# A change to a kernel

A Trainium2 kernel in Tile for eight cores. Each change is traced through the code before it is run; then its result is given, and at the end why.

## The inputs

From the reference program:

~~~python
D_MODEL = 1024
BATCH = 1
SEQ = 512
DEPTH = 1
CHUNK = 64
Q_BLOCK = 128
N_META = 16
SB_HEADS = 8
SB_HEAD_DIM = 64
GLA_HEADS = 4
GLA_HEAD_DK = 128
GLA_HEAD_DV = 256
GATE_RANK = 16
GATE_TAU = 16.0
D_FF = 2816
CONV_W = 3
N_BRANCHES = 2
EPS = 1e-6
SB_WIDTH = SB_HEADS * SB_HEAD_DIM
GLA_K_WIDTH = GLA_HEADS * GLA_HEAD_DK
GLA_V_WIDTH = GLA_HEADS * GLA_HEAD_DV
IN_WIDTHS = (SB_WIDTH, SB_WIDTH, SB_WIDTH, GLA_K_WIDTH, GLA_K_WIDTH, GLA_V_WIDTH, GLA_V_WIDTH, GATE_RANK, N_BRANCHES * D_MODEL)
IN_TOTAL = 3 * SB_WIDTH + 2 * GLA_K_WIDTH + 2 * GLA_V_WIDTH + GATE_RANK + N_BRANCHES * D_MODEL
kernel_name = "hybrid_stickbreak_gla_convffn_block"
_drawn_inputs = setup_float32
def setup_float32(seed: int = 0) -> dict:
    key = jax.random.key(0)
    ks = jax.random.split(key, 20)
    f32 = jnp.float32
    def nrm(k, shape, scale):
        return jax.random.normal(k, shape, f32) * scale
    def gain(k, n):
        return 1.0 + 0.02 * jax.random.normal(k, (DEPTH, n), f32)
    return {
        "x": nrm(ks[0], (BATCH, SEQ, D_MODEL), 1.0),
        "meta_tokens": nrm(ks[1], (N_META, D_MODEL), 1.0),
        "norm_mix_pre": gain(ks[2], D_MODEL),
        "w_in": nrm(ks[3], (DEPTH, D_MODEL, IN_TOTAL), D_MODEL ** -0.5),
        "w_gk_up": nrm(ks[4], (DEPTH, GATE_RANK, GLA_K_WIDTH), GATE_RANK ** -0.5),
        "b_gk": nrm(ks[5], (DEPTH, GLA_K_WIDTH), 0.1),
        "gla_head_norm": gain(ks[6], GLA_HEAD_DV),
        "w_sb_out": nrm(ks[7], (DEPTH, SB_WIDTH, D_MODEL), SB_WIDTH ** -0.5),
        "w_gla_out": nrm(ks[8], (DEPTH, GLA_V_WIDTH, D_MODEL), GLA_V_WIDTH ** -0.5),
        "w_o": nrm(ks[9], (DEPTH, D_MODEL, D_MODEL), D_MODEL ** -0.5),
        "norm_mix_post": gain(ks[10], D_MODEL),
        "norm_ffn_pre": gain(ks[11], D_MODEL),
        "w_ffn_up": nrm(ks[12], (DEPTH, D_MODEL, D_FF), D_MODEL ** -0.5),
        "w_ffn_gate": nrm(ks[13], (DEPTH, D_MODEL, D_FF), D_MODEL ** -0.5),
        "conv_w": nrm(ks[14], (DEPTH, CONV_W, D_FF), CONV_W ** -0.5),
        "conv_b": nrm(ks[15], (DEPTH, D_FF), 0.02),
        "w_ffn_down": nrm(ks[16], (DEPTH, D_FF, D_MODEL), D_FF ** -0.5),
        "norm_ffn_post": gain(ks[17], D_MODEL),
    }
def setup_float32(seed=0):
    import zlib
    import numpy as np
    out = dict(_drawn_inputs(seed))
    spreads = {}
    factors = {'gla_head_norm': 4.892,
     'norm_mix_post': 3.547,
     'norm_ffn_pre': 3.407,
     'conv_b': 4.79,
     'norm_ffn_post': 4.973}
    for name, (base, spread) in spreads.items():
        noise = np.random.default_rng([zlib.crc32(name.encode()), seed]).standard_normal(out[name].shape)
        drawn = base * np.exp(spread * noise) if base else spread * noise
        out[name] = __import__('jax').numpy.asarray(drawn.astype(out[name].dtype))
    for name, factor in factors.items():
        out[name] = (out[name] * factor).astype(out[name].dtype)
    return out
def setup_inputs():
    return {k: jnp.asarray(v).astype(jnp.bfloat16) for k, v in setup_float32(0).items()}
~~~

## The kernel

This version passes the check below. Parts that the changes do not touch are left out, as marked.

~~~python
from concourse import mybir, bass
from concourse.masks import make_identity
F = mybir.ActivationFunctionType
A = mybir.AluOpType
G = [list(range(8))]
ALL = ("core_a", "core_b", "hbm")
def input_shard_spec():
    return {
        "w_gk_up": (None, None, ("core_a", "core_b")),
        "b_gk": (None, ("core_a", "core_b")),
        "gla_head_norm": (None, "hbm"),
        "w_ffn_up": (None, None, ALL),
        "w_ffn_gate": (None, None, ALL),
        "conv_w": (None, None, ALL),
        "conv_b": (None, ALL),
    }
def kernel(tc, ins, outs):
    nc = tc.nc
    bf = mybir.dt.bfloat16
    f32 = mybir.dt.float32
    V, S, P, T = nc.vector, nc.scalar, nc.gpsimd, nc.tensor
    out = outs[0]
    x = ins["x"]
    HALF = [(0, 272), (272, 256)]
    EPS = 1e-6
    with tc.sbuf_pool(name="sb", bufs=1) as pool, tc.psum_pool(name="ps", bufs=1) as psum, nc.allow_low_precision(reason="gates are sent as bf16"), tc.manual_schedule(engines={mybir.EngineType.PE, mybir.EngineType.Activation, mybir.EngineType.DVE}):
        def sb(shape, dt, name, tag=None):
            return pool.tile(shape, dt, name=name, tag=tag or name)
        def ps(tag, n, shape=None, dt=None):
            return psum.tile(shape or [128, 512], dt or f32, name=tag, tag=tag, bufs=n)
        LNEXP = "natural_log_exp_and_others"
# ... lines 32 to 38 left out
        epsc = sb([128, 1], f32, "epsc")
# ... lines 40 to 42 left out
        ident = sb([128, 128], bf, "ident")
        make_identity(nc, ident[:])
        def warm(n, cols=512):
            w = ps("p", 5)
            for _ in range(n):
                T.matmul(w[:, 0:cols], lhsT=ones[:], rhs=onef[:, 0:cols], start=True, stop=True)
# ... lines 49 to 52 left out
        P.affine_select(out=negtri[:], in_=negone[:], pattern=[[-1, 128]], compare_op=A.is_ge, fill=0.0, base=0, channel_multiplier=1)
        smask = sb([128, 128], bf, "smask")
        P.memset(smask[:], 0.0)
        P.affine_select(out=smask[:], in_=smask[:], pattern=[[1, 128]], compare_op=A.is_ge, fill=-1e30, base=-1, channel_multiplier=-1)
        cmask = sb([128, 128], bf, "cmask")
        P.affine_select(out=cmask[:], in_=ones[:], pattern=[[1, 128]], compare_op=A.is_ge, fill=0.0, base=0, channel_multiplier=-1)
        pairm = sb([128, 2, 64], f32, "pairm")
        for a in range(2):
            for b in range(2):
                P.tensor_copy(pairm[64 * a:64 * a + 64, b, :], ident[64 * a:64 * a + 64, 64 * a:64 * a + 64])
        xt = [sb([128, 1024], bf, f"x{j}") for j in range(5)]
        nc.sync.dma_start(out=xt[0][16:128, :], in_=x[0, 0:112, :])
        S.dma_start(out=xt[0][0:16, :], in_=ins["meta_tokens"][:, :])
        S.dma_start(out=xt[4][0:16, :], in_=x[0, 496:512, :])
        for j in range(1, 4):
            nc.sync.dma_start(out=xt[j][:], in_=x[0, 128 * j - 16:128 * j + 112, :])
        gprow = sb([8, 128], bf, "gprow")
        vrow = sb([18, 128], bf, "vrow")
        S.dma_start(out=gprow[:], in_=ins["norm_mix_pre"][0].rearrange("(k p) -> k p", p=128))
        S.dma_start(out=vrow[16:17, :], in_=ins["b_gk"][0:1, :])
        nc.sync.dma_start(out=vrow[17:18, :], in_=ins["gla_head_norm"][0:1, :])
        win = ins["w_in"]
        groups = [("q", 64 * pid, 64), ("k", 512 + 64 * pid, 64), ("glr", 4608, 16), ("v", 1024 + 64 * pid, 64),
                  ("gv", 2560 + 128 * pid, 128), ("gk", 2048 + 128 * hid, 128), ("gq", 1536 + 128 * hid, 128),
# ... lines 77 to 79 left out
        for nm, off, n in groups:
# ... lines 81 to 83 left out
        for nm, off, n in groups:
# ... lines 85 to 90 left out
        for nm, off, n in groups:
# ... lines 92 to 94 left out
                xo = sb([66, 1024], bf, "xo")
# ... lines 96 to 104 left out
        for w, nm in ((wsb, "w_sb_out"), (wgl, "w_gla_out"), (wo, "w_o")):
            for i in range(4 if nm == "w_sb_out" else 8):
                nc.sync.dma_start(out=w[:, i, :], in_=ins[nm][0, 128 * i:128 * i + 128, :])
        wup = sb([128, 8, 352], bf, "wup")
        wga = sb([128, 8, 352], bf, "wga")
        for w, nm in ((wup, "w_ffn_up"), (wga, "w_ffn_gate")):
            for i in range(4):
                nc.sync.dma_start(out=w[:, 2 * i:2 * i + 2, :], in_=ins[nm][0, 256 * i:256 * i + 256, :].rearrange("(k p) c -> p k c", p=128))
        MT = [(0, 128), (128, 128), (256, 96)]
        crow = sb([12, 128], bf, "crow")
        P.memset(crow[:], 0.0)
        for m, (m0, mn) in enumerate(MT):
            nc.sync.dma_start(out=crow[4 * m:4 * m + 3, 0:mn], in_=ins["conv_w"][0, :, m0:m0 + mn])
            nc.sync.dma_start(out=crow[4 * m + 3:4 * m + 4, 0:mn], in_=ins["conv_b"][0:1, m0:m0 + mn])
        cw = sb([128, 3, 4], f32, "cw")
        gfp = sb([128, 512], bf, "gfp")
        for hf in range(2):
            nc.sync.dma_start(out=gfp[64 * hf:64 * hf + 64, :], in_=ins["norm_ffn_post"][0:1, 512 * hf:512 * hf + 512].broadcast_to([64, 512]))
        wd = [[], [], []]
        wsrc = ins["w_ffn_down"][0].rearrange("(r q) c -> q r c", q=352)
        wd2tag = ["x0", "x1", "x2", "x3", "x4", "w_gq", "w_gk", "w_gr"]
        def load_wd(m, rows, first=None):
            m0, mn = MT[m]
            for r in rows:
                t = sb([128, 1024], bf, f"wd{m}_{r}", wd2tag[r] if m == 2 else None)
                wd[m].append(t)
                if first is not None and r == rows[0]:
                    first(t)
                for c in range(2):
                    nc.sync.dma_start(out=t[0:mn, 512 * c:512 * c + 512], in_=wsrc[m0:m0 + mn, r, 512 * c:512 * c + 512])
        load_wd(0, range(8))
        load_wd(1, range(5))
        pvc = ps("z", 3, [128, 512], bf)
        T.transpose(pvc[:, 0:8], gprow[:], ident[0:8, 0:8])
        g_pre = sb([128, 8], f32, "g_pre")
        hnT = sb([128, 8, 528], bf, "hnT")
# ... lines 141 to 144 left out
        COL = {0: 0, 4: 1, 1: 2, 2: 3, 3: 4}
        dgs = {}
        pts = {}
        def kn(j):
            return 128 if j < 4 else 16
        def sqA(j):
            S.activation(junk[:], xt[j][:], F.Square, accum_out=ssq[:, COL[j]:COL[j] + 1])
        def sqV(j):
            n = kn(j)
            V.scalar_tensor_tensor(junk2[0:n, :], xt[j][0:n, :], 1.0, xt[j][0:n, :], A.mult, A.mult, accum_out=ssq[0:n, COL[j]:COL[j] + 1])
        def rstd(a, b):
            S.activation(lg[:, a:b], ssq[:, a:b], F.Ln, scale=1.0 / 1024, bias=epsc[:])
            S.activation(rs[:, a:b], lg[:, a:b], F.Exp, scale=-0.5)
        def diag(j):
            n = kn(j)
            dgs[j] = sb([128, 128], bf, f"dg{j}")
            V.tensor_scalar(dgs[j][0:n, 0:n], ident[0:n, 0:n], rs[0:n, COL[j]:COL[j] + 1], None, A.mult)
        def tr(j):
            n = kn(j)
            pts[j] = []
            for hf in range(2):
                pt = ps("p", 5)
                pts[j].append(pt)
                for k in range(4):
                    T.matmul(pt[:, 128 * k:128 * k + n], lhsT=xt[j][0:n, 128 * (4 * hf + k):128 * (4 * hf + k) + 128], rhs=dgs[j][0:n, 0:n], start=True, stop=True)
        def evac(j, hf, eng):
            n = kn(j)
            pt = pts[j][hf]
            if eng is V:
                V.tensor_tensor(hnT[:, 4 * hf:4 * hf + 4, 128 * j:128 * j + n], pt[:].rearrange("p (k t) -> p k t", k=4)[:, :, 0:n],
                                g_pre[:, 4 * hf:4 * hf + 4].unsqueeze(2).broadcast_to([128, 4, n]), A.mult)
            else:
                for k in range(4):
                    S.activation(hnT[:, 4 * hf + k, 128 * j:128 * j + n], pt[:, 128 * k:128 * k + n], F.Identity, scale=g_pre[:, 4 * hf + k:4 * hf + k + 1])
# ... lines 179 to 181 left out
        V.tensor_copy(g_pre[:], pvc[:, 0:8])
# ... lines 183 to 213 left out
        HALFG = [(14, 258), (272, 256)]
        def proj(nm, hf, m=128, halves=HALF):
            t0, tn = halves[hf]
            pt = ps("p", 5)
            for k in range(8):
                T.matmul(pt[0:m, 0:tn], lhsT=wsl[nm][:, k, 0:m], rhs=hnT[:, k, t0:t0 + tn], start=(k == 0), stop=(k == 7))
            return pt, t0, tn
        qT = sb([64, 528], bf, "qT")
        kT = sb([64, 528], bf, "kT")
        for hf in range(2):
# ... lines 224 to 233 left out
        vcol = sb([128, 18], f32, "vcol")
        pvc = ps("z", 3, [128, 512], bf)
        T.transpose(pvc[:, 0:18], vrow[:], ident[0:18, 0:18])
        V.tensor_copy(vcol[:], pvc[:, 0:18])
        g_post, g_fpre, ghn = vcol[:, 0:8], vcol[:, 8:16], vcol[:, 17:18]
        nbgk = sb([128, 1], f32, "nbgk")
        V.tensor_scalar(nbgk[:], vcol[:, 16:17], -1.0, None, A.mult)
        vt = sb([128, 5, 192], bf, "vt")
        def vproj(js):
            pt = ps("p", 5)
            for u, j in enumerate(js):
                n = kn(j)
                for k in range(8):
                    T.matmul(pt[0:n, 192 * u:192 * u + 192], lhsT=hnT[:, k, 128 * j:128 * j + n], rhs=wsl["v"][:, k, :], start=(k == 0), stop=(k == 7))
            return pt, js
        def vevac(a):
            pt, js = a
            n = kn(js[0])
            V.tensor_copy(vt[0:n, js[0]:js[0] + len(js), :], pt[0:n, 0:192 * len(js)].rearrange("p (u c) -> p u c", u=len(js)))
        v01 = vproj((0, 1))
        sp = sb([128, 528], f32, "sp")
        for t0, tn in HALF:
# ... lines 256 to 260 left out
        ZP = [(0, 0, 512, 0, 0), (1, 128, 400, 1, 0), (0, 512, 16, 1, 400), (2, 256, 272, 2, 0), (3, 384, 144, 2, 272), (4, 512, 16, 2, 416)]
        BW = [512, 416, 416]
        spz = sb([128, 3, 512], bf, "spz")
        wz = sb([128, 3, 512], bf, "wz")
# ... lines 265 to 278 left out
        C = sb([128, 528], f32, "C")
# ... lines 280 to 284 left out
        D = sb([128, 528], f32, "D")
# ... lines 286 to 294 left out
        S.preload_act_table_set(LNEXP)
# ... lines 296 to 303 left out
        for hf in range(2):
            pt, t0, tn = proj("gk", hf)
            V.tensor_tensor(kt[:, t0:t0 + tn], pt[:, 0:tn], ek[:, t0:t0 + tn], A.mult)
        for b in range(3):
# ... lines 308 to 323 left out
        for hf in range(2):
# ... lines 325 to 327 left out
        grs = []
        def srmul(hf):
            pt, t0, tn = grs[hf]
            V.tensor_tensor(sr[:, t0:t0 + tn], sr[:, t0:t0 + tn], pt[:, 0:tn], A.mult)
        def sigm(name, pt, tn, outs_):
            e = sb([128, 272], f32, name)
            S.activation(e[:, 0:tn], pt[:, 0:tn], F.Exp, scale=-1.0)
            S.activation(e[:, 0:tn], e[:, 0:tn], F.Ln, bias=1.0)
            for o_, i_ in outs_(e):
                S.activation(o_, i_, F.Exp, scale=-1.0)
        for hf in range(2):
# ... lines 339 to 346 left out
        sbs = sb([128, 8, 66], bf, "sbs")
        po = [ps("z", 3) for _ in HALF]
        for hi_, (t0, tn) in enumerate(HALF):
# ... lines 350 to 356 left out
        pa = ps("p", 5)
        pa4 = ps("p", 5)
# ... lines 359 to 364 left out
        U = sb([128, 4, 128], f32, "U")
        Tb = sb([128, 4, 128], bf, "Tb")
        V.tensor_copy(U[:, 0, :], pb[:, 0:128])
        att = sb([128, 5, 128], bf, "att")
        srmul(0)
        for c in range(4):
# ... lines 371 to 373 left out
            if c == 2:
                V.tensor_tensor(att[:, 0:4, :], pa[:].rearrange("p (a b) -> p a b", a=4), cmask[:].unsqueeze(1).broadcast_to([128, 4, 128]), A.mult)
                V.tensor_tensor(att[0:16, 4, 0:16], pa4[0:16, 0:16], cmask[0:16, 0:16], A.mult)
        srmul(1)
        xoT = sb([128, 8, 66], bf, "xoT")
        pxo = ps("p", 5, [128, 8, 66], bf)
        for k in range(8):
            T.transpose(pxo[:, k, :], xo[:, 128 * k:128 * k + 128], ident[0:66, 0:66])
        V.tensor_copy(sbs[:, 0:4, 0:64], po[0][:, 16:272].rearrange("p (r t) -> p r t", r=4))
        V.tensor_copy(sbs[:, 4:8, 0:64], po[1][:, 0:256].rearrange("p (r t) -> p r t", r=4))
        V.tensor_copy(sbs[:, :, 64:66], po[0][:, 14:16].unsqueeze(1).broadcast_to([128, 8, 2]))
        grx = sb([128, 8, 132], bf, "grx")
        srx = sb([128, 8, 66], bf, "srx")
        orx = sb([128, 8, 66], bf, "orx")
        qs = sb([16, 8, 66], bf, "qs")
        qrx = sb([16, 8, 66], bf, "qrx")
        c16 = sb([16, 128], bf, "c16")
        P.memset(c16[:], 1.0 / 16)
        PAT = "R P S F -> S P R F"
        gts = sb([128, 8, 132], bf, "gts")
# ... lines 394 to 397 left out
        def gate(gi, nm, hf):
            pt, t0, tn = proj(nm, hf, halves=HALFG)
            def rest():
                g4 = gts[:, 4 * hf:4 * hf + 4, 66 * gi:66 * gi + 64]
                if hf == 0:
                    sigm(f"e{nm}0", pt, tn, lambda e: [(g4, e[:, 2:258].rearrange("p (r t) -> p r t", r=4)), (gts[:, :, 66 * gi + 64:66 * gi + 66], e[:, 0:2].unsqueeze(1).broadcast_to([128, 8, 2]))])
                else:
                    sigm(f"e{nm}1", pt, tn, lambda e: [(g4, e[:, 0:256].rearrange("p (r t) -> p r t", r=4))])
            return rest
        def omm(hf):
            t0, tn = HALF[hf]
            poo = ps("p", 5)
            poos[hf] = poo
            for st in range(2):
                for j in range(st, 5):
                    n = kn(j)
                    lo, hi = max(128 * j, t0), min(128 * j + n, t0 + tn)
                    if lo >= hi:
                        continue
                    if st == 0:
                        T.matmul(poo[:, lo - t0:hi - t0], lhsT=vt[0:n, j, 64:192], rhs=att[0:n, j, lo - 128 * j:hi - 128 * j], start=(lo == t0), stop=False, skip_group_check=True)
                    else:
                        T.matmul(poo[:, lo - t0:hi - t0], lhsT=Tb[:, j - 1, :], rhs=qt[:, lo:hi], start=False, stop=False, skip_group_check=True)
        def osquare(hf):
            t0, tn = HALF[hf]
            x0 = 14 if hf == 0 else 0
            S.activation(osq[:, t0 + x0:t0 + tn], poos[hf][:, x0:tn], F.Square)
        def oscale(hf):
            t0, tn = HALF[hf]
            x0 = 16 if hf == 0 else 0
            V.scalar_tensor_tensor(os_[:, 4 * hf:4 * hf + 4, 0:64], poos[hf][:, x0:x0 + 256].rearrange("p (r t) -> p r t", r=4), ghn, sr[:, t0 + x0:t0 + x0 + 256].rearrange("p (r t) -> p r t", r=4), A.mult, A.mult)
            if hf == 0:
                V.scalar_tensor_tensor(hal[:], poos[hf][:, 14:16], ghn, sr[:, 14:16], A.mult, A.mult)
                V.tensor_copy(os_[:, :, 64:66], hal[:].unsqueeze(1).broadcast_to([128, 8, 2]))
        def ossq(hf):
            t0, tn = HALF[hf]
            x0 = 14 if hf == 0 else 0
            pss = ps("z", 3)
            T.matmul(pss[0:16, x0:tn], lhsT=ones[:, 0:16], rhs=osq[:, t0 + x0:t0 + tn], start=True, stop=True)
            x0 = 16 if hf == 0 else 0
            if hf == 0:
                V.tensor_copy(qs[:, :, 64:66], pss[0:16, 14:16].unsqueeze(1).broadcast_to([16, 8, 2]))
            V.tensor_copy(qs[:, 4 * hf:4 * hf + 4, 0:64], pss[0:16, x0:x0 + 256].rearrange("p (r t) -> p r t", r=4))
        with tc.collective(replica_groups=G, shared_outs=[srx[:], orx[:], grx[:], qrx[:]], sems=4) as cc:
            cc.remote_dma_broadcast_einops(srx[:], sbs[:], remote_sem=cc.sems[0], rearrange=PAT)
            gsA = gate(0, "gs", 0)
            omm(0)
# ... lines 445 to 447 left out
            gsB = gate(0, "gs", 1)
            gsA()
            ossq(0)
            ossq(1)
            cc.remote_dma_broadcast_einops(qrx[:], qs[:], remote_sem=cc.sems[3], rearrange=PAT)
            oscale(0)
            oscale(1)
            cc.remote_dma_broadcast_einops(orx[:], os_[:], remote_sem=cc.sems[1], rearrange=PAT)
            ggA = gate(1, "gg", 0)
            gsB()
            ggB = gate(1, "gg", 1)
            V.tensor_copy(xoT[:], pxo[:])
            ggA()
            cc.wait_inc(cc.sems[0], 16, acquire=[srx[:]])
            cc.wait_inc(cc.sems[3], 16, acquire=[qrx[:]])
            cc.wait_inc(cc.sems[1], 16, acquire=[orx[:]])
            sbx = sb([128, 4, 66], bf, "sbx")
            s2 = srx[:].rearrange("p (h b) t -> p b h t", b=2)
# ... lines 466 to 476 left out
            cc.remote_dma_broadcast_einops(grx[:], gts[:], remote_sem=cc.sems[2], rearrange=PAT)
            cc.wait_inc(cc.sems[2], 16, acquire=[grx[:]])
        mp = sb([128, 8, 66], bf, "mp", "osq")
        psb = [ps("z", 3) for _ in range(2)]
        on = sb([128, 8, 66], bf, "on", "kt")
        V.tensor_tensor(on[:].rearrange("p (h b) t -> p h b t", b=2), orx[:].rearrange("p (h b) t -> p h b t", b=2), rsh[:].unsqueeze(2).broadcast_to([128, 4, 2, 66]), A.mult)
        pgl = [ps("p", 5) for _ in range(2)]
        for hf in range(2):
# ... lines 485 to 488 left out
        pcw = ps("z", 3, [128, 512], bf)
        T.transpose(pcw[:, 0:12], crow[:], ident[0:12, 0:12])
        V.tensor_copy(cw[:].rearrange("p a b -> p (a b)"), pcw[:, 0:12])
        ysb = sb([128, 8, 66], bf, "ysb")
        ygl = sb([128, 8, 66], bf, "ygl")
        for hf in range(2):
            S.activation(ysb[:, 4 * hf:4 * hf + 4, :], psb[hf][:, 0:264].rearrange("p (a b) -> p a b", a=4), F.Copy)
            for m in range(4):
# ... lines 497 to 500 left out
        for hf in range(2):
            sl = slice(4 * hf, 4 * hf + 4)
            V.tensor_tensor(ysb[:, sl, :], ysb[:, sl, :], grx[:, sl, 0:66], A.mult)
            V.tensor_tensor(ygl[:, sl, :], ygl[:, sl, :], grx[:, sl, 66:132], A.mult)
# ... lines 505 to 508 left out
        for kh in range(2):
            for hf in range(2):
# ... lines 511 to 514 left out
                if kh == 1:
                    v4 = pmx[hf][:, 0:264].rearrange("p (a b) -> p a b", a=4)
                    S.activation(msq[:, 4 * hf:4 * hf + 4, :], v4, F.Square)
                    V.tensor_tensor(mg[:, 4 * hf:4 * hf + 4, :], v4, g_post[:, 4 * hf:4 * hf + 4].unsqueeze(2).broadcast_to([128, 4, 66]), A.mult)
        def chan_rstd(sq, eps, nm):
            pr = ps("z", 3)
            for k in range(8):
                T.matmul(pr[:, 0:66], lhsT=ones[:], rhs=sq[:, k, :], start=(k == 0), stop=(k == 7))
            ln = sb([128, 66], f32, "ln" + nm)
            rr = sb([128, 66], bf, "rr" + nm)
            S.activation(ln[:], pr[:, 0:66], F.Ln, scale=1.0 / 1024, bias=eps[:])
            S.activation(rr[:], ln[:], F.Exp, scale=-0.5)
            return rr
        r1 = chan_rstd(msq, epsc, "a")
        warm(6)
        h1 = sb([128, 8, 66], bf, "h1", "qt")
        hg = sb([128, 8, 66], bf, "hg")
        hsq = sb([128, 8, 66], bf, "hsq", "kT")
        for hf in range(2):
# ... lines 534 to 537 left out
        r2 = chan_rstd(hsq, epsc, "b")
        for hf in range(2):
            sl = slice(4 * hf, 4 * hf + 4)
            V.tensor_tensor(hg[:, sl, :], h1[:, sl, :], g_fpre[:, sl].unsqueeze(2).broadcast_to([128, 4, 66]), A.mult)
        hs = [sb([128, 4, 64], bf, f"hs{i}") for i in range(2)]
        hh = sb([128, 8, 2], bf, "hh")
        for hf in range(2):
            sl = slice(4 * hf, 4 * hf + 4)
            V.tensor_tensor(hs[hf][:], hg[:, sl, 0:64], r2[:, 0:64].unsqueeze(1).broadcast_to([128, 4, 64]), A.mult)
        V.tensor_tensor(hh[:], hg[:, :, 64:66], r2[:, 64:66].unsqueeze(1).broadcast_to([128, 8, 2]), A.mult)
        load_wd(1, range(5, 8), lambda t: V.tensor_copy(t[0:1, 0:1], hs[1][0:1, 0, 0:1]))
        load_wd(2, range(8))
        hrx = [sb([128, 8, 4, 64], bf, f"hrx{i}", ["wz", "hrx1"][i]) for i in range(2)]
        with tc.collective(replica_groups=G, shared_outs=[hrx[0][:], hrx[1][:]], sems=2) as cc:
            for hf in range(2):
                cc.remote_dma_broadcast_einops(hrx[hf][:].rearrange("p r k t -> p r (k t)"), hs[hf][:].rearrange("p k t -> p (k t)"), remote_sem=cc.sems[hf], repeat="R p f -> S p R f")
            for hf in range(2):
                cc.wait_inc(cc.sems[hf], 16, acquire=[hrx[hf][:]])
        S.preload_act_table(F.Gelu_apprx_tanh)
        warm(5)
        pht = ps("z", 3, [128, 512], bf)
        for k in range(8):
            hf = k // 4
            T.transpose(pht[64 * hf:64 * hf + 64, 128 * (k % 4):128 * (k % 4) + 128], h1[:, k, 0:64], ident[:])
        h1t = sb([128, 512], bf, "h1t")
        V.tensor_copy(h1t[:], pht[:])
        phal = ps("z", 3)
        for m, (m0, mn) in enumerate(MT):
# ... lines 566 to 568 left out
        arx = [sb([128, 8, 64], bf, f"arx{m}") for m in range(3)]
# ... lines 570 to 572 left out
        for m, (m0, mn) in enumerate(MT):
# ... lines 574 to 577 left out
        def mmF(pt, w, m, ks):
            m0, mn = MT[m]
            for k in ks:
                T.matmul(pt[0:mn, :].rearrange("p (r t) -> p r t", r=8), lhsT=w[:, k, m0:m0 + mn], rhs=hrx[k // 4][:, :, k % 4, :], start=(k == 0), stop=(k == 7), skip_group_check=True)
        def conv(m, pu):
            mn = MT[m][1]
            y = sb([128, 512], f32, "y", ["sp", "C", "D"][m])
            S.activation(y[0:mn, :], pu[0:mn, :], F.Identity, scale=cw[0:mn, m, 2:3], bias=cw[0:mn, m, 3:4])
            V.scalar_tensor_tensor(y[0:mn, 1:512], pu[0:mn, 0:511], cw[0:mn, m, 1:2], y[0:mn, 1:512], A.mult, A.add)
            V.scalar_tensor_tensor(y[0:mn, 2:512], pu[0:mn, 0:510], cw[0:mn, m, 0:1], y[0:mn, 2:512], A.mult, A.add)
            V.tensor_tensor(y[0:mn, 0:2], y[0:mn, 0:2], hc[0:mn, m, :], A.add)
            return y
        def gelu(m, y):
            mn = MT[m][1]
            ges[m] = sb([128, 512], f32, "ge", ["eq", "ek", "sr"][m])
            S.activation(ges[m][0:mn, :], y[0:mn, :], F.Gelu_apprx_tanh)
        with tc.collective(replica_groups=G, shared_outs=[a[:] for a in arx], sems=3) as cc:
            def fin(m):
                mn = MT[m][1]
                V.tensor_tensor(acs[m][0:mn].rearrange("p r t -> p (r t)"), ges[m][0:mn, :], pgs[m][0:mn, :], A.mult)
                cc.remote_dma_broadcast_einops(arx[m][:], acs[m][:], remote_sem=cc.sems[m], rearrange=PAT)
            pus = [ps("p", 5) for _ in range(3)]
            mmF(pus[0], wup, 0, range(4))
            mmF(pus[1], wup, 1, range(4))
# ... lines 602 to 607 left out
            mmF(pus[2], wup, 2, range(8))
# ... lines 609 to 616 left out
            for m in range(3):
                cc.wait_inc(cc.sems[m], 16, acquire=[arx[m][:]])
        pd = ps("z", 3)
        nmm = 0
        for m, (m0, mn) in enumerate(MT):
            for r in range(8):
                for hf in range(2):
                    T.matmul(pd[64 * hf:64 * hf + 64, :], lhsT=arx[m][0:mn, r, :], rhs=wd[m][r][0:mn, 512 * hf:512 * hf + 512], start=(m == 0 and r == 0), stop=(m == 2 and r == 7), skip_group_check=True)
        jk = sb([128, 512], bf, "jk")
        fss = sb([128, 1], f32, "fss")
        S.activation(jk[:], pd[:], F.Square, accum_out=fss[:])
        fg = sb([128, 512], f32, "fg")
        V.tensor_tensor(fg[:], pd[:], gfp[:], A.mult)
        ppr = ps("z", 3)
        T.matmul(ppr[:, 0:1], lhsT=pairm[:].rearrange("p a b -> p (a b)"), rhs=fss[:], start=True, stop=True)
        fl = sb([128, 1], f32, "fl")
        fr = sb([128, 1], f32, "fr")
        S.activation(fl[:], ppr[:, 0:1], F.Ln, scale=1.0 / 1024, bias=epsc[:])
        S.activation(fr[:], fl[:], F.Exp, scale=-0.5)
        fo = [sb([128, 256], bf, f"fo{i}") for i in range(2)]
        frx = [sb([128, 8, 256], bf, f"frx{i}", ["hnT", "y4"][i]) for i in range(2)]
        with tc.collective(replica_groups=G, shared_outs=[a[:] for a in frx], sems=2) as cc:
            for i in range(2):
                sl = slice(256 * i, 256 * i + 256)
                V.scalar_tensor_tensor(fo[i][:], fg[:, sl], fr[:], h1t[:, sl], A.mult, A.add)
                cc.remote_dma_broadcast_einops(frx[i][:], fo[i][:], remote_sem=cc.sems[i], repeat="R p f -> S p R f")
            for i in range(2):
                cc.wait_inc(cc.sems[i], 16, acquire=[frx[i][:]])
                for hf in range(2):
                    q = nc.sync if hf == 0 else S
                    q.dma_start(out=out[0, :, 512 * hf + 256 * i:512 * hf + 256 * i + 256].rearrange("(r t) c -> t r c", r=8), in_=frx[i][64 * hf:64 * hf + 64, :, :])
~~~

## The check

Each version is built for the chip and then run in the instruction-level simulator with its race detector on. The run must end, and the outputs must be finite and agree with the reference within bounds. A version can fail by a data race, a semaphore race, a deadlock, NaN or inf, wrong values, a read of memory that it has not written, or a refusal by the build. The simulator fills memory that was never written with NaN and refuses most reads of bytes that still belong to an earlier tile. Tile gives a tile its slot at its first write; tiles of one tag take their slots in the order in which the code first writes them, while other ready work may be reordered; a deadlock over slots is found when the kernel is built.

## Change 1, to the kernel above

~~~diff
--- before.py
+++ after.py
@@ -23,7 +23,7 @@
     x = ins["x"]
     HALF = [(0, 272), (272, 256)]
     EPS = 1e-6
-    with tc.sbuf_pool(name="sb", bufs=1) as pool, tc.psum_pool(name="ps", bufs=1) as psum, nc.allow_low_precision(reason="gates are sent as bf16"), tc.manual_schedule(engines={mybir.EngineType.PE, mybir.EngineType.Activation, mybir.EngineType.DVE}):
+    with tc.sbuf_pool(name="sb", bufs=1) as pool, tc.psum_pool(name="ps", bufs=1) as psum, nc.allow_low_precision(reason="gates are sent as bf16"), tc.manual_schedule(engines={mybir.EngineType.PE, mybir.EngineType.Activation, mybir.EngineType.DVE, mybir.EngineType.SP}):
         def sb(shape, dt, name, tag=None):
             return pool.tile(shape, dt, name=name, tag=tag or name)
         def ps(tag, n, shape=None, dt=None):
@@ -56,21 +56,21 @@
         P.affine_select(out=smask[:], in_=smask[:], pattern=[[1, 128]], compare_op=A.is_ge, fill=-1e30, base=-1, channel_multiplier=-1)
         cmask = sb([128, 128], bf, "cmask")
         P.affine_select(out=cmask[:], in_=ones[:], pattern=[[1, 128]], compare_op=A.is_ge, fill=0.0, base=0, channel_multiplier=-1)
-        pairm = sb([128, 2, 64], f32, "pairm")
-        for a in range(2):
-            for b in range(2):
-                P.tensor_copy(pairm[64 * a:64 * a + 64, b, :], ident[64 * a:64 * a + 64, 64 * a:64 * a + 64])
+        quad = sb([128, 4, 32], f32, "quad")
+        for a in range(4):
+            for b in range(4):
+                P.tensor_copy(quad[32 * a:32 * a + 32, b, :], ident[32 * a:32 * a + 32, 32 * a:32 * a + 32])
         xt = [sb([128, 1024], bf, f"x{j}") for j in range(5)]
         nc.sync.dma_start(out=xt[0][16:128, :], in_=x[0, 0:112, :])
         S.dma_start(out=xt[0][0:16, :], in_=ins["meta_tokens"][:, :])
         S.dma_start(out=xt[4][0:16, :], in_=x[0, 496:512, :])
         for j in range(1, 4):
             nc.sync.dma_start(out=xt[j][:], in_=x[0, 128 * j - 16:128 * j + 112, :])
-        gprow = sb([8, 128], bf, "gprow")
-        vrow = sb([18, 128], bf, "vrow")
-        S.dma_start(out=gprow[:], in_=ins["norm_mix_pre"][0].rearrange("(k p) -> k p", p=128))
-        S.dma_start(out=vrow[16:17, :], in_=ins["b_gk"][0:1, :])
-        nc.sync.dma_start(out=vrow[17:18, :], in_=ins["gla_head_norm"][0:1, :])
+        gprow = sb([10, 128], bf, "gprow")
+        vrow = sb([16, 128], bf, "vrow")
+        S.dma_start(out=gprow[0:8, :], in_=ins["norm_mix_pre"][0].rearrange("(k p) -> k p", p=128))
+        S.dma_start(out=gprow[8:9, :], in_=ins["b_gk"][0:1, :])
+        S.dma_start(out=gprow[9:10, :], in_=ins["gla_head_norm"][0:1, :])
         win = ins["w_in"]
         groups = [("q", 64 * pid, 64), ("k", 512 + 64 * pid, 64), ("glr", 4608, 16), ("v", 1024 + 64 * pid, 64),
                   ("gv", 2560 + 128 * pid, 128), ("gk", 2048 + 128 * hid, 128), ("gq", 1536 + 128 * hid, 128),
@@ -117,9 +117,9 @@
             nc.sync.dma_start(out=crow[4 * m:4 * m + 3, 0:mn], in_=ins["conv_w"][0, :, m0:m0 + mn])
             nc.sync.dma_start(out=crow[4 * m + 3:4 * m + 4, 0:mn], in_=ins["conv_b"][0:1, m0:m0 + mn])
         cw = sb([128, 3, 4], f32, "cw")
-        gfp = sb([128, 512], bf, "gfp")
-        for hf in range(2):
-            nc.sync.dma_start(out=gfp[64 * hf:64 * hf + 64, :], in_=ins["norm_ffn_post"][0:1, 512 * hf:512 * hf + 512].broadcast_to([64, 512]))
+        gfp = sb([128, 256], bf, "gfp")
+        for q in range(4):
+            nc.sync.dma_start(out=gfp[32 * q:32 * q + 32, :], in_=ins["norm_ffn_post"][0:1, 256 * q:256 * q + 256].broadcast_to([32, 256]))
         wd = [[], [], []]
         wsrc = ins["w_ffn_down"][0].rearrange("(r q) c -> q r c", q=352)
         wd2tag = ["x0", "x1", "x2", "x3", "x4", "w_gq", "w_gk", "w_gr"]
@@ -135,8 +135,8 @@
         load_wd(0, range(8))
         load_wd(1, range(5))
         pvc = ps("z", 3, [128, 512], bf)
-        T.transpose(pvc[:, 0:8], gprow[:], ident[0:8, 0:8])
-        g_pre = sb([128, 8], f32, "g_pre")
+        T.transpose(pvc[:, 0:10], gprow[:], ident[0:10, 0:10])
+        g_pre = sb([128, 10], f32, "g_pre")
         hnT = sb([128, 8, 528], bf, "hnT")
         lg = sb([128, 5], f32, "lg")
         rs = sb([128, 5], f32, "rs")
@@ -179,7 +179,7 @@
         sqV(4)
         sqA(0)
         rstd(0, 1)
-        V.tensor_copy(g_pre[:], pvc[:, 0:8])
+        V.tensor_copy(g_pre[:], pvc[:, 0:10])
         diag(0)
         tr(0)
         warm(2)
@@ -212,10 +212,12 @@
         evac(3, 0, S)
         evac(3, 1, V)
         HALFG = [(14, 258), (272, 256)]
-        def proj(nm, hf, m=128, halves=HALF):
+        def proj(nm, hf, m=128, halves=HALF, between=None):
             t0, tn = halves[hf]
             pt = ps("p", 5)
             for k in range(8):
+                if k == 5 and between is not None:
+                    between()
                 T.matmul(pt[0:m, 0:tn], lhsT=wsl[nm][:, k, 0:m], rhs=hnT[:, k, t0:t0 + tn], start=(k == 0), stop=(k == 7))
             return pt, t0, tn
         qT = sb([64, 528], bf, "qT")
@@ -231,13 +233,9 @@
                 T.matmul(pgr[32 * i:32 * i + 16, 0:132], lhsT=wsl["glr"][:, k, 0:16], rhs=hnT[:, k, 132 * i:132 * i + 132], start=(k == 0), stop=(k == 7), tile_position=(0, 32 * i))
         for i in range(4):
             V.tensor_copy(glr[:, 132 * i:132 * i + 132], pgr[32 * i:32 * i + 16, 0:132])
-        vcol = sb([128, 18], f32, "vcol")
-        pvc = ps("z", 3, [128, 512], bf)
-        T.transpose(pvc[:, 0:18], vrow[:], ident[0:18, 0:18])
-        V.tensor_copy(vcol[:], pvc[:, 0:18])
-        g_post, g_fpre, ghn = vcol[:, 0:8], vcol[:, 8:16], vcol[:, 17:18]
+        ghn = g_pre[:, 9:10]
         nbgk = sb([128, 1], f32, "nbgk")
-        V.tensor_scalar(nbgk[:], vcol[:, 16:17], -1.0, None, A.mult)
+        V.tensor_scalar(nbgk[:], g_pre[:, 8:9], -1.0, None, A.mult)
         vt = sb([128, 5, 192], bf, "vt")
         def vproj(js):
             pt = ps("p", 5)
@@ -292,6 +290,14 @@
         v4 = vproj((4,))
         vevac(v23)
         vevac(v4)
+        xoT = sb([128, 8, 66], bf, "xoT")
+        pxo = ps("p", 5, [128, 8, 66], bf)
+        for k in range(8):
+            T.transpose(pxo[:, k, :], xo[:, 128 * k:128 * k + 128], ident[0:66, 0:66])
+        vcol = sb([128, 16], f32, "vcol")
+        pvc = ps("p", 5, [128, 512], bf)
+        T.transpose(pvc[:, 0:16], vrow[:], ident[0:16, 0:16])
+        g_post, g_fpre = vcol[:, 0:8], vcol[:, 8:16]
         S.preload_act_table_set(LNEXP)
         eq = sb([128, 528], f32, "eq")
         ek = sb([128, 528], f32, "ek")
@@ -304,6 +310,9 @@
         for hf in range(2):
             pt, t0, tn = proj("gk", hf)
             V.tensor_tensor(kt[:, t0:t0 + tn], pt[:, 0:tn], ek[:, t0:t0 + tn], A.mult)
+            if hf == 0:
+                V.tensor_copy(vcol[:], pvc[:, 0:16])
+                V.tensor_copy(xoT[:], pxo[:])
         for b in range(3):
             for (j, q0, n, bb, o) in ZP:
                 if bb != b:
@@ -355,7 +364,7 @@
                 for cg in range(2):
                     T.matmul(po[hi_][64 * cg:64 * cg + 64, lo - t0:hi - t0], lhsT=vt[0:kk, j, 0:64], rhs=wz[0:kk, b, o + lo - q0:o + hi - q0], start=(lo == t0 and j == 0), stop=False, skip_group_check=True)
         pa = ps("p", 5)
-        pa4 = ps("p", 5)
+        pa4 = ps("z", 3)
         for j in range(5):
             n = kn(j)
             T.matmul((pa[0:n, 128 * j:128 * j + n] if j < 4 else pa4[0:n, 0:n]), lhsT=kt[:, 128 * j:128 * j + n], rhs=qt[:, 128 * j:128 * j + n], start=True, stop=True, skip_group_check=True)
@@ -364,25 +373,18 @@
             T.matmul(pb[:, 128 * c:128 * c + 128], lhsT=ktok[:, c, :], rhs=vt[:, c, 64:192], start=True, stop=True, skip_group_check=True)
         U = sb([128, 4, 128], f32, "U")
         Tb = sb([128, 4, 128], bf, "Tb")
+        att = sb([128, 5, 128], bf, "att")
+        V.tensor_tensor(att[:, 0:4, :], pa[:].rearrange("p (a b) -> p a b", a=4), cmask[:].unsqueeze(1).broadcast_to([128, 4, 128]), A.mult)
+        V.tensor_tensor(att[0:16, 4, 0:16], pa4[0:16, 0:16], cmask[0:16, 0:16], A.mult)
         V.tensor_copy(U[:, 0, :], pb[:, 0:128])
-        att = sb([128, 5, 128], bf, "att")
-        srmul(0)
         for c in range(4):
             if c > 0:
                 V.scalar_tensor_tensor(U[:, c, :], U[:, c - 1, :], en[:, c - 1:c], pb[:, 128 * c:128 * c + 128], A.mult, A.add)
             S.activation(Tb[:, c, :], U[:, c, :], F.Identity, scale=en[:, c:c + 1])
-            if c == 2:
-                V.tensor_tensor(att[:, 0:4, :], pa[:].rearrange("p (a b) -> p a b", a=4), cmask[:].unsqueeze(1).broadcast_to([128, 4, 128]), A.mult)
-                V.tensor_tensor(att[0:16, 4, 0:16], pa4[0:16, 0:16], cmask[0:16, 0:16], A.mult)
+        srmul(0)
         srmul(1)
-        xoT = sb([128, 8, 66], bf, "xoT")
-        pxo = ps("p", 5, [128, 8, 66], bf)
-        for k in range(8):
-            T.transpose(pxo[:, k, :], xo[:, 128 * k:128 * k + 128], ident[0:66, 0:66])
-        V.tensor_copy(sbs[:, 0:4, 0:64], po[0][:, 16:272].rearrange("p (r t) -> p r t", r=4))
-        V.tensor_copy(sbs[:, 4:8, 0:64], po[1][:, 0:256].rearrange("p (r t) -> p r t", r=4))
-        V.tensor_copy(sbs[:, :, 64:66], po[0][:, 14:16].unsqueeze(1).broadcast_to([128, 8, 2]))
-        grx = sb([128, 8, 132], bf, "grx")
+        grx = sb([128, 8, 66], bf, "grx")
+        g2rx = sb([128, 8, 66], bf, "g2rx")
         srx = sb([128, 8, 66], bf, "srx")
         orx = sb([128, 8, 66], bf, "orx")
         qs = sb([16, 8, 66], bf, "qs")
@@ -390,17 +392,19 @@
         c16 = sb([16, 128], bf, "c16")
         P.memset(c16[:], 1.0 / 16)
         PAT = "R P S F -> S P R F"
-        gts = sb([128, 8, 132], bf, "gts")
+        gts = sb([128, 8, 66], bf, "gts")
+        gts2 = sb([128, 8, 66], bf, "gts2")
         os_ = sb([128, 8, 66], bf, "os")
         osq = sb([128, 528], bf, "osq")
         hal = sb([128, 2], f32, "hal")
         poos = [None, None]
-        def gate(gi, nm, hf):
-            pt, t0, tn = proj(nm, hf, halves=HALFG)
+        def gate(gi, nm, hf, between=None):
+            pt, t0, tn = proj(nm, hf, halves=HALFG, between=between)
+            dst = (gts, gts2)[gi]
             def rest():
-                g4 = gts[:, 4 * hf:4 * hf + 4, 66 * gi:66 * gi + 64]
+                g4 = dst[:, 4 * hf:4 * hf + 4, 0:64]
                 if hf == 0:
-                    sigm(f"e{nm}0", pt, tn, lambda e: [(g4, e[:, 2:258].rearrange("p (r t) -> p r t", r=4)), (gts[:, :, 66 * gi + 64:66 * gi + 66], e[:, 0:2].unsqueeze(1).broadcast_to([128, 8, 2]))])
+                    sigm(f"e{nm}0", pt, tn, lambda e: [(g4, e[:, 2:258].rearrange("p (r t) -> p r t", r=4)), (dst[:, :, 64:66], e[:, 0:2].unsqueeze(1).broadcast_to([128, 8, 2]))])
                 else:
                     sigm(f"e{nm}1", pt, tn, lambda e: [(g4, e[:, 0:256].rearrange("p (r t) -> p r t", r=4))])
             return rest
@@ -438,29 +442,34 @@
             if hf == 0:
                 V.tensor_copy(qs[:, :, 64:66], pss[0:16, 14:16].unsqueeze(1).broadcast_to([16, 8, 2]))
             V.tensor_copy(qs[:, 4 * hf:4 * hf + 4, 0:64], pss[0:16, x0:x0 + 256].rearrange("p (r t) -> p r t", r=4))
-        with tc.collective(replica_groups=G, shared_outs=[srx[:], orx[:], grx[:], qrx[:]], sems=4) as cc:
+        with tc.collective(replica_groups=G, shared_outs=[srx[:], orx[:], grx[:], qrx[:], g2rx[:]], sems=5) as cc:
             cc.remote_dma_broadcast_einops(srx[:], sbs[:], remote_sem=cc.sems[0], rearrange=PAT)
             gsA = gate(0, "gs", 0)
+            gsB = gate(0, "gs", 1)
             omm(0)
             omm(1)
             osquare(0)
             osquare(1)
-            gsB = gate(0, "gs", 1)
             gsA()
-            ossq(0)
-            ossq(1)
+            oscale(0)
+            def between():
+                ossq(0)
+                ossq(1)
+            ggA = gate(1, "gg", 0, between)
+            oscale(1)
             cc.remote_dma_broadcast_einops(qrx[:], qs[:], remote_sem=cc.sems[3], rearrange=PAT)
-            oscale(0)
-            oscale(1)
             cc.remote_dma_broadcast_einops(orx[:], os_[:], remote_sem=cc.sems[1], rearrange=PAT)
-            ggA = gate(1, "gg", 0)
             gsB()
-            ggB = gate(1, "gg", 1)
-            V.tensor_copy(xoT[:], pxo[:])
-            ggA()
+            cc.remote_dma_broadcast_einops(grx[:], gts[:], remote_sem=cc.sems[2], rearrange=PAT)
             cc.wait_inc(cc.sems[0], 16, acquire=[srx[:]])
             cc.wait_inc(cc.sems[3], 16, acquire=[qrx[:]])
             cc.wait_inc(cc.sems[1], 16, acquire=[orx[:]])
+            cc.wait_inc(cc.sems[2], 16, acquire=[grx[:]])
+            ggB = gate(1, "gg", 1)
+            V.tensor_copy(sbs[:, 0:4, 0:64], po[0][:, 16:272].rearrange("p (r t) -> p r t", r=4))
+            V.tensor_copy(sbs[:, 4:8, 0:64], po[1][:, 0:256].rearrange("p (r t) -> p r t", r=4))
+            V.tensor_copy(sbs[:, :, 64:66], po[0][:, 14:16].unsqueeze(1).broadcast_to([128, 8, 2]))
+            ggA()
             sbx = sb([128, 4, 66], bf, "sbx")
             s2 = srx[:].rearrange("p (h b) t -> p b h t", b=2)
             V.tensor_copy(sbx[0:64], s2[0:64, 0])
@@ -474,8 +483,8 @@
             S.activation(lnh[:], phs[:, 0:264], F.Ln, scale=1.0 / 256, bias=epsc[:])
             S.activation(rsh[:].rearrange("p a b -> p (a b)"), lnh[:], F.Exp, scale=-0.5)
             ggB()
-            cc.remote_dma_broadcast_einops(grx[:], gts[:], remote_sem=cc.sems[2], rearrange=PAT)
-            cc.wait_inc(cc.sems[2], 16, acquire=[grx[:]])
+            cc.remote_dma_broadcast_einops(g2rx[:], gts2[:], remote_sem=cc.sems[4], rearrange=PAT)
+            cc.wait_inc(cc.sems[4], 16, acquire=[g2rx[:]])
         mp = sb([128, 8, 66], bf, "mp", "osq")
         psb = [ps("z", 3) for _ in range(2)]
         on = sb([128, 8, 66], bf, "on", "kt")
@@ -486,13 +495,11 @@
                 mb = 4 * hf + m
                 for k in range(4):
                     T.matmul(psb[hf][:, 66 * m:66 * m + 66], lhsT=wsb[:, k, 128 * mb:128 * mb + 128], rhs=sbx[:, k, :], start=(k == 0), stop=(k == 3), skip_group_check=True)
-        pcw = ps("z", 3, [128, 512], bf)
-        T.transpose(pcw[:, 0:12], crow[:], ident[0:12, 0:12])
-        V.tensor_copy(cw[:].rearrange("p a b -> p (a b)"), pcw[:, 0:12])
         ysb = sb([128, 8, 66], bf, "ysb")
         ygl = sb([128, 8, 66], bf, "ygl")
         for hf in range(2):
             S.activation(ysb[:, 4 * hf:4 * hf + 4, :], psb[hf][:, 0:264].rearrange("p (a b) -> p a b", a=4), F.Copy)
+            V.tensor_tensor(ysb[:, 4 * hf:4 * hf + 4, :], ysb[:, 4 * hf:4 * hf + 4, :], grx[:, 4 * hf:4 * hf + 4, :], A.mult)
             for m in range(4):
                 mb = 4 * hf + m
                 for k in range(8):
@@ -500,8 +507,7 @@
             S.activation(ygl[:, 4 * hf:4 * hf + 4, :], pgl[hf][:, 0:264].rearrange("p (a b) -> p a b", a=4), F.Copy)
         for hf in range(2):
             sl = slice(4 * hf, 4 * hf + 4)
-            V.tensor_tensor(ysb[:, sl, :], ysb[:, sl, :], grx[:, sl, 0:66], A.mult)
-            V.tensor_tensor(ygl[:, sl, :], ygl[:, sl, :], grx[:, sl, 66:132], A.mult)
+            V.tensor_tensor(ygl[:, sl, :], ygl[:, sl, :], g2rx[:, sl, :], A.mult)
             V.tensor_tensor(mp[:, sl, :], ysb[:, sl, :], ygl[:, sl, :], A.add)
         pmx = [ps("p", 5) for _ in range(2)]
         msq = sb([128, 8, 66], bf, "msq", "qT")
@@ -539,28 +545,33 @@
         for hf in range(2):
             sl = slice(4 * hf, 4 * hf + 4)
             V.tensor_tensor(hg[:, sl, :], h1[:, sl, :], g_fpre[:, sl].unsqueeze(2).broadcast_to([128, 4, 66]), A.mult)
-        hs = [sb([128, 4, 64], bf, f"hs{i}") for i in range(2)]
+        hs = [sb([128, 2, 64], bf, f"hs{i}") for i in range(4)]
         hh = sb([128, 8, 2], bf, "hh")
-        for hf in range(2):
-            sl = slice(4 * hf, 4 * hf + 4)
-            V.tensor_tensor(hs[hf][:], hg[:, sl, 0:64], r2[:, 0:64].unsqueeze(1).broadcast_to([128, 4, 64]), A.mult)
+        for i in range(4):
+            V.tensor_tensor(hs[i][:], hg[:, 2 * i:2 * i + 2, 0:64], r2[:, 0:64].unsqueeze(1).broadcast_to([128, 2, 64]), A.mult)
         V.tensor_tensor(hh[:], hg[:, :, 64:66], r2[:, 64:66].unsqueeze(1).broadcast_to([128, 8, 2]), A.mult)
-        load_wd(1, range(5, 8), lambda t: V.tensor_copy(t[0:1, 0:1], hs[1][0:1, 0, 0:1]))
+        load_wd(1, range(5, 8), lambda t: V.tensor_copy(t[0:1, 0:1], hs[3][0:1, 0, 0:1]))
         load_wd(2, range(8))
-        hrx = [sb([128, 8, 4, 64], bf, f"hrx{i}", ["wz", "hrx1"][i]) for i in range(2)]
-        with tc.collective(replica_groups=G, shared_outs=[hrx[0][:], hrx[1][:]], sems=2) as cc:
-            for hf in range(2):
-                cc.remote_dma_broadcast_einops(hrx[hf][:].rearrange("p r k t -> p r (k t)"), hs[hf][:].rearrange("p k t -> p (k t)"), remote_sem=cc.sems[hf], repeat="R p f -> S p R f")
-            for hf in range(2):
-                cc.wait_inc(cc.sems[hf], 16, acquire=[hrx[hf][:]])
+        hrx = [sb([128, 8, 2, 64], bf, f"hrx{i}") for i in range(4)]
+        with tc.collective(replica_groups=G, shared_outs=[a[:] for a in hrx], sems=4) as cc:
+            for i in range(4):
+                cc.remote_dma_broadcast_einops(hrx[i][:].rearrange("p r k t -> p r (k t)"), hs[i][:].rearrange("p k t -> p (k t)"), remote_sem=cc.sems[i], repeat="R p f -> S p R f")
+            for i in range(4):
+                cc.wait_inc(cc.sems[i], 16, acquire=[hrx[i][:]])
         S.preload_act_table(F.Gelu_apprx_tanh)
         warm(5)
-        pht = ps("z", 3, [128, 512], bf)
-        for k in range(8):
-            hf = k // 4
-            T.transpose(pht[64 * hf:64 * hf + 64, 128 * (k % 4):128 * (k % 4) + 128], h1[:, k, 0:64], ident[:])
-        h1t = sb([128, 512], bf, "h1t")
-        V.tensor_copy(h1t[:], pht[:])
+        h1t = []
+        for g in range(2):
+            pht = ps("z", 3, [128, 256], bf)
+            for k in range(8):
+                q = k // 2
+                T.transpose(pht[32 * q:32 * q + 32, 128 * (k % 2):128 * (k % 2) + 128], h1[:, k, 32 * g:32 * g + 32], ident[:], tile_position=(0, 32 * q))
+            h1t.append((sb([128, 256], bf, f"h1t{g}"), pht))
+        for t, pht in h1t:
+            V.tensor_copy(t[:], pht[:])
+        pcw = ps("z", 3, [128, 512], bf)
+        T.transpose(pcw[:, 0:12], crow[:], ident[0:12, 0:12])
+        V.tensor_copy(cw[:].rearrange("p a b -> p (a b)"), pcw[:, 0:12])
         phal = ps("z", 3)
         for m, (m0, mn) in enumerate(MT):
             for k in range(8):
@@ -578,7 +589,7 @@
         def mmF(pt, w, m, ks):
             m0, mn = MT[m]
             for k in ks:
-                T.matmul(pt[0:mn, :].rearrange("p (r t) -> p r t", r=8), lhsT=w[:, k, m0:m0 + mn], rhs=hrx[k // 4][:, :, k % 4, :], start=(k == 0), stop=(k == 7), skip_group_check=True)
+                T.matmul(pt[0:mn, :].rearrange("p (r t) -> p r t", r=8), lhsT=w[:, k, m0:m0 + mn], rhs=hrx[k // 2][:, :, k % 2, :], start=(k == 0), stop=(k == 7), skip_group_check=True)
         def conv(m, pu):
             mn = MT[m][1]
             y = sb([128, 512], f32, "y", ["sp", "C", "D"][m])
@@ -597,15 +608,17 @@
                 V.tensor_tensor(acs[m][0:mn].rearrange("p r t -> p (r t)"), ges[m][0:mn, :], pgs[m][0:mn, :], A.mult)
                 cc.remote_dma_broadcast_einops(arx[m][:], acs[m][:], remote_sem=cc.sems[m], rearrange=PAT)
             pus = [ps("p", 5) for _ in range(3)]
-            mmF(pus[0], wup, 0, range(4))
-            mmF(pus[1], wup, 1, range(4))
+            for m in range(3):
+                mmF(pus[m], wup, m, range(2))
+            mmF(pus[0], wup, 0, range(2, 4))
+            mmF(pus[1], wup, 1, range(2, 4))
             mmF(pus[0], wup, 0, range(4, 8))
             y0 = conv(0, pus[0])
             gelu(0, y0)
             mmF(pus[1], wup, 1, range(4, 8))
             y1 = conv(1, pus[1])
             gelu(1, y1)
-            mmF(pus[2], wup, 2, range(8))
+            mmF(pus[2], wup, 2, range(2, 8))
             for m in range(3):
                 pgs[m] = ps("p", 5)
                 mmF(pgs[m], wga, m, range(8))
@@ -616,32 +629,47 @@
             S.preload_act_table_set(LNEXP)
             for m in range(3):
                 cc.wait_inc(cc.sems[m], 16, acquire=[arx[m][:]])
-        pd = ps("z", 3)
-        nmm = 0
-        for m, (m0, mn) in enumerate(MT):
+        pd = [ps("z", 3) for _ in range(2)]
+        def down(g, m):
+            mn = MT[m][1]
             for r in range(8):
-                for hf in range(2):
-                    T.matmul(pd[64 * hf:64 * hf + 64, :], lhsT=arx[m][0:mn, r, :], rhs=wd[m][r][0:mn, 512 * hf:512 * hf + 512], start=(m == 0 and r == 0), stop=(m == 2 and r == 7), skip_group_check=True)
-        jk = sb([128, 512], bf, "jk")
-        fss = sb([128, 1], f32, "fss")
-        S.activation(jk[:], pd[:], F.Square, accum_out=fss[:])
-        fg = sb([128, 512], f32, "fg")
-        V.tensor_tensor(fg[:], pd[:], gfp[:], A.mult)
-        ppr = ps("z", 3)
-        T.matmul(ppr[:, 0:1], lhsT=pairm[:].rearrange("p a b -> p (a b)"), rhs=fss[:], start=True, stop=True)
-        fl = sb([128, 1], f32, "fl")
-        fr = sb([128, 1], f32, "fr")
-        S.activation(fl[:], ppr[:, 0:1], F.Ln, scale=1.0 / 1024, bias=epsc[:])
-        S.activation(fr[:], fl[:], F.Exp, scale=-0.5)
-        fo = [sb([128, 256], bf, f"fo{i}") for i in range(2)]
-        frx = [sb([128, 8, 256], bf, f"frx{i}", ["hnT", "y4"][i]) for i in range(2)]
+                for q in range(4):
+                    T.matmul(pd[g][32 * q:32 * q + 32, 0:256], lhsT=arx[m][0:mn, r, 32 * g:32 * g + 32], rhs=wd[m][r][0:mn, 256 * q:256 * q + 256], start=(m == 0 and r == 0), stop=(m == 2 and r == 7), skip_group_check=True, tile_position=(0, 32 * q))
+        fss = [sb([128, 1], f32, f"fss{g}") for g in range(2)]
+        fg = [sb([128, 256], f32, f"fg{g}") for g in range(2)]
+        fo = [sb([128, 256], bf, f"fo{g}") for g in range(2)]
+        frx = [sb([128, 8, 256], bf, f"frx{g}", ["hnT", "frx1"][g]) for g in range(2)]
+        def stats(g):
+            jk = sb([128, 256], bf, f"jk{g}")
+            S.activation(jk[:], pd[g][:, 0:256], F.Square, accum_out=fss[g][:])
+            V.tensor_tensor(fg[g][:], pd[g][:, 0:256], gfp[:], A.mult)
+        def norm(g):
+            ppr = ps("p", 5)
+            T.matmul(ppr[:, 0:1], lhsT=quad[:].rearrange("p a b -> p (a b)"), rhs=fss[g][:], start=True, stop=True)
+            fl = sb([128, 1], f32, f"fl{g}")
+            fr = sb([128, 1], f32, f"fr{g}")
+            S.activation(fl[:], ppr[:, 0:1], F.Ln, scale=1.0 / 1024, bias=epsc[:])
+            S.activation(fr[:], fl[:], F.Exp, scale=-0.5)
+            V.scalar_tensor_tensor(fo[g][:], fg[g][:], fr[:], h1t[g][0][:], A.mult, A.add)
         with tc.collective(replica_groups=G, shared_outs=[a[:] for a in frx], sems=2) as cc:
-            for i in range(2):
-                sl = slice(256 * i, 256 * i + 256)
-                V.scalar_tensor_tensor(fo[i][:], fg[:, sl], fr[:], h1t[:, sl], A.mult, A.add)
-                cc.remote_dma_broadcast_einops(frx[i][:], fo[i][:], remote_sem=cc.sems[i], repeat="R p f -> S p R f")
-            for i in range(2):
-                cc.wait_inc(cc.sems[i], 16, acquire=[frx[i][:]])
-                for hf in range(2):
-                    q = nc.sync if hf == 0 else S
-                    q.dma_start(out=out[0, :, 512 * hf + 256 * i:512 * hf + 256 * i + 256].rearrange("(r t) c -> t r c", r=8), in_=frx[i][64 * hf:64 * hf + 64, :, :])
+            def send(g):
+                cc.remote_dma_broadcast_einops(frx[g][:], fo[g][:], remote_sem=cc.sems[g], repeat="R p f -> S p R f")
+            def store(g, q, eng):
+                eng.dma_start(out=out[0, :, 256 * q:256 * q + 256].rearrange("(r g t) c -> g t r c", r=8, g=2)[g], in_=frx[g][32 * q:32 * q + 32, :, :])
+            for m in range(3):
+                down(0, m)
+            stats(0)
+            down(1, 0)
+            norm(0)
+            send(0)
+            down(1, 1)
+            down(1, 2)
+            stats(1)
+            norm(1)
+            send(1)
+            cc.wait_inc(cc.sems[0], 16, acquire=[frx[0][:]])
+            for q in range(4):
+                store(0, q, nc.sync)
+            cc.wait_inc(cc.sems[1], 16, acquire=[frx[1][:]])
+            for q in range(4):
+                store(1, q, nc.sync if q % 2 == 0 else S)
~~~

### Trace

1. Hunks in diff order.
- SP joins `manual_schedule`.
- `pairm` becomes `quad` [128,4,32] f32.
- `gprow` grows to 10 rows and takes `b_gk` and `gla_head_norm`; `vrow` shrinks to 16.
- `gfp` becomes [128,256], in four 32-partition loads.
- The first `pvc` and `g_pre` get 10 columns.
- `proj` gains `between` at k == 5.
- `ghn` and `nbgk` come from `g_pre`.
- The `xoT`/`pxo` transposes and the second `pvc` move up, into tag "p".
- `pa4` moves from "p" to "z".
- `att` moves ahead of `U`; `srmul` moves after the loop.
- The three `sbs` copies move into the collective.
- `grx`/`gts` split, adding `g2rx`/`gts2` and a fifth semaphore.
- The gate, square and scale calls are reordered.
- `pcw` moves later.
- `hs`/`hrx` become four; `h1t` becomes two tiles.
- `mmF` indexes `k // 2`.
- `down`, `stats`, `norm` and the stores work per token half.

2. SP in manual order. Its queue now runs in code order. The waiting loads are `load_wd(1, range(5, 8), ...)`, whose first tile is first written by `V.tensor_copy(t[0:1, 0:1], hs[3][0:1, 0, 0:1])`, and `load_wd(2, ...)`, which reuses x0 to x4 and three weight tags. Does something earlier need a later SP transfer? `wd[1][5]` is first read in `down(0, 1)`, and the final stores follow. `x3` is last read in `tr(3)`, far earlier. No cycle shows on the printed lines.

3. `quad`. For a=0, b=0..3, partitions 0 to 31 copy `ident[0:32, 0:32]`; for a=3, partitions 96 to 127 copy `ident[96:128, 96:128]`. So quad[p, b, t] is 1 where p mod 32 equals t. The matmul with `fss[g]` sums p, p+32, p+64, p+96 for each output row: the four 256-column quarters of one token. This suits the 1/1024 scale. GpSimd works on SBUF only here, which is legal.

4. Gains. Row 8 of `gprow` is `b_gk`, row 9 `gla_head_norm`. The transpose takes 10 partitions with `ident[0:10, 0:10]`, and `V.tensor_copy(g_pre[:], pvc[:, 0:10])` writes all ten columns before `ghn = g_pre[:, 9:10]` is read. `evac` uses columns 0 to 7 only. `vrow` rows 0 to 15 are loaded in left-out lines; `g_post` and `g_fpre` keep their columns. `vcol` is copied after `proj("gk", 0)`, before its first printed reader `mg`.

5. "p" slots near `pxo`. Two of five slots are held from the transposes until the copies after gk half 0. `proj("gk", 0)` needs one more. The left-out lines 296 to 303 may take others; on the printed lines three remain.

6. `sbs`. Is the source of the first broadcast written? The old order was the three `V.tensor_copy(sbs...)`, then the collective with `cc.remote_dma_broadcast_einops(srx[:], sbs[:], remote_sem=cc.sems[0], rearrange=PAT)`. The new code keeps that send as the first line of the collective, while `V.tensor_copy(sbs[:, 0:4, 0:64], po[0][:, 16:272]...)`, the 4:8 copy and the 64:66 copy come after `ggB = gate(1, "gg", 1)`, which follows `cc.wait_inc(cc.sems[2], 16, acquire=[grx[:]])`.

7. Could another line write `sbs` first? It is created by `sbs = sb([128, 8, 66], bf, "sbs")` under its own tag. After it come `po` and its matmuls; the left-out stretch 350 to 356 sits in that loop and the old copies from `po` covered all of `sbs`: 0:4 and 4:8 in 0:64, and 64:66. The added lines 359 to 364 region shows only `pa` and `pb` work. No other printed writer exists, and `sbs` is the destination of no DMA. A dependency runs from an earlier write to a later read in trace order; at the send there is no earlier write, so nothing makes it wait for the copies. The later copies are instead ordered after the send, as a write after a read.

8. What the send reads. All 8 x 66 bf16 columns, 1056 bytes a partition, have never been written, and the tile has not had the first write that gives it a slot. The simulator's NaN fill or a leftover from another tile is what lies there. On every schedule the send precedes the copies, since the dependence is in that direction. Were the read let through, `srx` would carry NaN into `sbx`, `psb` and `ysb`; but the read itself comes first.

9. Does a slot deadlock precede it? `po[0]` and `po[1]` now hold two "z" slots through `ossq`, since their last readers are the late copies; `pa4` holds the third until the second `att` product. `ossq(0)` can take the slot freed by `pa4`. `ossq(1)` follows when the `qs` copies of half 0 have read `pss`. On DVE those copies come after `oscale(0)`, whose inputs `poos[0]` and `sr` are ready earlier. With slots taken from a free pool this moves; a strict rotation would make `pss` wait for `po[0]`, whose release stands later on the same DVE order, and that would be a cycle. The scheduler allocates from the free pool, so the cycle is not established.

10. `between` inside `proj`. The `ossq` matmuls go to a different tile, hence another bank, so the open group of `pt` keeps its has_written bits; the Trainium skill's PSUM page confines the clearing to the bank and quadrants written.

11. Gates. `gts` is complete after `gsB()` and sent to `grx` on sems[2]; `gts2` after `ggB()` and sent to `g2rx` on sems[4]. Each semaphore has one send and one wait of 16. `ysb` uses `grx`, `ygl` uses `g2rx`, both [128,8,66].

12. FFN pieces. k=0 gives `hrx[0][:, :, 0, :]`, k=5 `hrx[2][:, :, 1, :]`, k=7 `hrx[3][:, :, 1, :]`. For `pus[2]` the ranges 0:2 then 2:8 start and stop once. `pcw` is copied to `cw` before `conv`.

13. Output. `pd[g]` rows 32q hold 32 tokens by 256 columns; each q lies in its own quadrant, so four starts at r=0 do not clear one another. `h1t[g]` uses k // 2 for quarter q and 128*(k % 2), matching. The store view picks g and 32 tokens for each r, 256 columns at 256q. Consistent.

14. Weighing. The send from unwritten `sbs` is certain on every order; the "z" question in step 9 is only possible, and would appear at build if at all. NaN downstream is a consequence of the same read. The forecast is that this version stops at a read of memory that no instruction has written.

Verdict before the run: it reads memory that it has not written, or goes out of bounds (chance of passing: 3 in 100).

### Result

The version read memory that it had not written, or went out of bounds.

~~~text
concourse.bass_interp.WorkerFailure: Worker process crashed during simulation: 2 (exit code 1), 7 (exit code 1)
Worker 2 raised RuntimeError: Attempt to read data for sbuf tensor sbs_658 (id: 88) accessed memory that's uninitialized
(The other workers' errors are in this exception's `raised`, and on stderr.)
~~~

## Trying a fix

Steps 6 to 8 found it: worker 2's `sbs_658` (id 88) is the source `sbs` of the first broadcast, sent before its three copies. The repair must write `sbs` before that send. Copying before the collective does so, and also frees both `po` slots before `ossq`.

~~~diff
--- before.py
+++ after.py
@@ -384,4 +384,7 @@
         srmul(0)
         srmul(1)
+        V.tensor_copy(sbs[:, 0:4, 0:64], po[0][:, 16:272].rearrange("p (r t) -> p r t", r=4))
+        V.tensor_copy(sbs[:, 4:8, 0:64], po[1][:, 0:256].rearrange("p (r t) -> p r t", r=4))
+        V.tensor_copy(sbs[:, :, 64:66], po[0][:, 14:16].unsqueeze(1).broadcast_to([128, 8, 2]))
         grx = sb([128, 8, 66], bf, "grx")
         g2rx = sb([128, 8, 66], bf, "g2rx")
@@ -467,7 +470,4 @@
             cc.wait_inc(cc.sems[2], 16, acquire=[grx[:]])
             ggB = gate(1, "gg", 1)
-            V.tensor_copy(sbs[:, 0:4, 0:64], po[0][:, 16:272].rearrange("p (r t) -> p r t", r=4))
-            V.tensor_copy(sbs[:, 4:8, 0:64], po[1][:, 0:256].rearrange("p (r t) -> p r t", r=4))
-            V.tensor_copy(sbs[:, :, 64:66], po[0][:, 14:16].unsqueeze(1).broadcast_to([128, 8, 2]))
             ggA()
             sbx = sb([128, 4, 66], bf, "sbx")
~~~

The copies cover all 8 x 66 columns of `sbs` before the send. Their source `po` is finished ahead of `pb` in TensorE order, so VectorE waits on nothing later, and two "z" slots come free earlier than before. No tile is added. The remaining risk is a second fault in the later FFN or output pieces, which the first run may never have reached; their indices and slots recount cleanly. Chance of passing: 86 in 100.

The patched version passed the check.

The run confirms that writing `sbs` before the first send closes the fault and that no second one follows in the simulator; the patched version was not run on a chip. The patch cures the fault. It gives up one part of the change, the move of the three copies behind the gates. By the same rule the first lines of the collective, ahead of the send, should also do, but that was not run. That freeing both `po` slots early mattered was not tested alone.

## Why change 1 failed

Tile takes dependencies from the order in which the code issues accesses, so a read placed first gets no edge from a later write, which is instead made to follow it. Before the change the copies stood ahead of the collective. That unwritten bytes may as a rule not be read is the check's own rule. A chip would be harmed too: the send would ship stale bytes to `srx`, from which `sbx` and the output projection are computed.

The trace in hindsight. Steps 6 to 8 decided it. Step 7 misspeaks with "The added lines 359 to 364 region": those lines are not added. The diff prints 359 to 361 and 364 as context, and they are `pa` and `pb` work; 362 and 363 are printed nowhere, and the message settles them. Step 9 leaves a slot cycle open; the run reached simulation, so the build found none. Step 5 rested on left-out lines too. Step 1 says that the second `pvc` moves up; it moves down, from behind the `glr` copies to behind `vevac(v4)`, and `pxo` had tag "p" already. Step 8's NaN in `sbx` was not run, since the read stopped first. The patched version keeps the change's "z" and "p" tags but copies `po` ahead of the collective.

To carry over. When writes that fill the source of a send or any other read are moved in a Tile kernel, check that every byte which that read takes is still written before it in code order; a later `wait_inc` on the received buffer protects only that buffer, not the source.
